# A change to a kernel

A Trainium2 kernel in raw Bass for eight cores. Each change is traced through the code before it is run; then its result is given, and at the end why.

## The inputs

From the reference program:

~~~python
D_MODEL = 1024
BATCH = 4
SEQ = 4096
DEPTH = 2
D_MIX = D_MODEL
N_MIXERS = 4
D_GROUP = D_MIX // N_MIXERS
HEADS_PER_MIXER = 4
HEAD_DIM = D_GROUP // HEADS_PER_MIXER
CHUNK = 128
CONF_KERNEL = 31
POOL_WINDOWS = (2, 4, 8, 16)
SHORT_KERNEL = 3
N_EXPERTS = 16
N_EXPERT_GROUPS = 4
EXPERTS_PER_GROUP = N_EXPERTS // N_EXPERT_GROUPS
TOP_K = 2
D_EXPERT = 512
D_IN_GMLP = 2 * D_GROUP
D_IN_CONF = 2 * D_GROUP
D_IN_POOL = D_GROUP
D_IN_SCONV = 3 * D_GROUP
D_IN = D_IN_GMLP + D_IN_CONF + D_IN_POOL + D_IN_SCONV
ALPHA = (2 * DEPTH) ** 0.25
BETA = (8 * DEPTH) ** -0.25
LN_EPS = 1e-5
RMS_EPS = 1e-6
kernel_name = "hybrid_gmlp_conformer_pool_shortconv_sharedrouter_moe"
def setup_inputs(seed: int = 0) -> dict:
    key = jax.random.key(seed)
    ks = jax.random.split(key, 24)
    L = DEPTH
    def nrm(k, shape, scale):
        return jax.random.normal(k, shape, jnp.float32) * scale
    return {
        "x": nrm(ks[0], (BATCH, SEQ, D_MODEL), 1.0),
        "w_in": nrm(ks[1], (L, D_MODEL, D_IN), D_MODEL ** -0.5),
        "gm_ln_g": 1.0 + nrm(ks[2], (L, D_GROUP), 0.02),
        "gm_ln_b": nrm(ks[3], (L, D_GROUP), 0.02),
        "gm_w_s": nrm(ks[4], (L, HEADS_PER_MIXER, CHUNK, CHUNK), CHUNK ** -0.5),
        "gm_b_s": 1.0 + nrm(ks[5], (L, HEADS_PER_MIXER, CHUNK), 0.02),
        "cf_dw_w": nrm(ks[6], (L, CONF_KERNEL, D_GROUP), CONF_KERNEL ** -0.5),
        "cf_dw_b": nrm(ks[7], (L, D_GROUP), 0.02),
        "cf_ln_g": 1.0 + nrm(ks[8], (L, D_GROUP), 0.02),
        "cf_ln_b": nrm(ks[9], (L, D_GROUP), 0.02),
        "cf_pw": nrm(ks[10], (L, D_GROUP, D_GROUP), D_GROUP ** -0.5),
        "pool_w": nrm(ks[11], (L, len(POOL_WINDOWS), HEAD_DIM, HEAD_DIM), HEAD_DIM ** -0.5),
        "pool_scale": 1.0 + nrm(ks[12], (L, D_GROUP), 0.02),
        "sc_w": nrm(ks[13], (L, SHORT_KERNEL, D_GROUP), SHORT_KERNEL ** -0.5),
        "mix_norm_g": 1.0 + nrm(ks[14], (L, D_MIX), 0.02),
        "w_o": nrm(ks[15], (L, D_MIX, D_MODEL), BETA * D_MIX ** -0.5),
        "ln1_g": 1.0 + nrm(ks[16], (L, D_MODEL), 0.02),
        "ln1_b": nrm(ks[17], (L, D_MODEL), 0.02),
        "router_w": nrm(ks[18], (D_MODEL, N_EXPERTS), D_MODEL ** -0.5),
        "router_b": nrm(ks[19], (N_EXPERTS,), 0.01),
        "exp_w_gate": nrm(ks[20], (L, N_EXPERTS, D_MODEL, D_EXPERT), D_MODEL ** -0.5),
        "exp_w_up": nrm(ks[21], (L, N_EXPERTS, D_MODEL, D_EXPERT), D_MODEL ** -0.5),
        "exp_w_down": nrm(ks[22], (L, N_EXPERTS, D_EXPERT, D_MODEL), BETA * D_EXPERT ** -0.5),
        "ln2_g": 1.0 + nrm(ks[23], (L, D_MODEL), 0.02),
        "ln2_b": nrm(jax.random.fold_in(ks[23], 1), (L, D_MODEL), 0.02),
    }
~~~

## The kernel

This version passes the check below. Parts that the changes do not touch are left out, as marked.

~~~python
from contextlib import ExitStack
import numpy as np
import concourse.bass as bass
import concourse.mybir as mybir
from concourse.bass_utils import run_bass_kernel_spmd
F32 = mybir.dt.float32
BF16 = mybir.dt.bfloat16
I32 = mybir.dt.int32
U32 = mybir.dt.uint32
ALU = mybir.AluOpType
AF = mybir.ActivationFunctionType
AX = mybir.AxisListType
_DSZ = {F32: 4, BF16: 2, I32: 4, U32: 4}
L = 2
D = 1024
NCORES = 8
SEQ = 4096
TM = 2048
HALO = 128
T = TM + HALO
NT = T // 128
NE = 16
DE = 512
NB = 512
ALPHA = float((2 * L) ** 0.25)
LN_EPS = 1e-5
RMS_EPS = 1e-6
BLOCKS = [(0, 128), (128, 512), (640, 512), (1152, 512), (1664, 384), (2048, 128)]
XW = D + 4
NQ = 24
# ... lines 31 to 33 left out
NROWS = TRASH0 + 128
NPP = 90
PP_DW = 0
PP_DWB = 62
PP_CLG = 64
PP_CLB = 66
PP_PSC = 68
PP_SCW = 70
PP_MG = 76
PP_BS = 82
PP_PG = 86
PAIRS = [(0, 1), (1, 2), (2, 3), (0, 2), (1, 3), (0, 3)]
# ... lines 46 to 48 left out
        def even(t):
            a, b, c = sorted(t)
            return b - a == c - b
        def perms(xs):
            if not xs:
                yield []
            for i in range(len(xs)):
                for rest in perms(xs[:i] + xs[i + 1:]):
                    yield [xs[i]] + rest
# ... lines 58 to 62 left out
POSA, POSB = _pair_positions()
PRE = (0, 1, 2, 5, 7, 9, 11, 13)
TICKS = 38
NPOS = 14
class Buf:
    def __init__(self, handle, dtype, whole):
        self.h = handle
        self.dtype = dtype
        self.whole = whole
        self.entries = {}
# ... lines 73 to 89 left out
    def __init__(self, pool):
        self.pool = pool
        self.seq = None
        self.first = None
        self.last = None
        self.slot = None
        self.left = 0
        self.hist = {}
    def __call__(self, f0=0, f1=None, p0=0, p1=None, fn=None, dt=None):
        pl = self.pool
        if f1 is None:
            f1 = pl.F
        if p1 is None:
            p1 = pl.P
        assert 0 <= f0 < f1 <= pl.F and 0 <= p0 < p1 <= pl.P, (pl.name, f0, f1, p0, p1)
        return Ref(self, p0, p1, f0, f1, fn)
class Ref:
    __slots__ = ("tile", "p0", "p1", "f0", "f1", "fn")
    def __init__(self, tile, p0, p1, f0, f1, fn):
        self.tile = tile
        self.p0 = p0
        self.p1 = p1
        self.f0 = f0
        self.f1 = f1
        self.fn = fn
    def v(self, fn):
        g = self.fn
        return Ref(self.tile, self.p0, self.p1, self.f0, self.f1, fn if g is None else (lambda ap: fn(g(ap))))
    @property
    def box(self):
        t = self.tile.pool
        if t.whole:
            return (0, t.P, 0, t.F * t.esz)
        return (self.p0, self.p1, self.f0 * t.esz, self.f1 * t.esz)
    @property
    def n(self):
        return self.f1 - self.f0
    @property
    def buf(self):
        return self.tile.pool.slots[self.tile.slot]
    @property
    def ap(self):
        a = self.buf.h[self.p0:self.p1, self.f0:self.f1]
        return a if self.fn is None else self.fn(a)
def _ov(a, b):
    return a[0] < b[1] and b[0] < a[1] and a[2] < b[3] and b[2] < a[3]
def _cov(o, i):
    return o[0] <= i[0] and i[1] <= o[1] and o[2] <= i[2] and i[3] <= o[3]
class Op:
    __slots__ = ("E", "fn", "w", "r", "dur", "idx", "npred", "succ", "ready", "kind", "nbytes", "newt", "tiles", "tab",
                 "end", "prio", "engs", "deps", "behind", "sk", "val", "lag")
class Eng:
    def __init__(self, name, eng):
        self.name = name
        self.e = eng
        self.ticket = 0
        self.seen = {}
LAT = 0.14
DMA_BW = {"sp": 0.26e6, "pool": 0.34e6}
DMA_LAT = 2.0
class Prog:
    def __init__(self, nc, st):
        self.nc = nc
        self.st = st
# ... lines 154 to 158 left out
        self.engs = [self.pe, self.act, self.dve, self.pool, self.sp]
        self.ops = []
        self.sems = {}
        for E in self.engs:
            self.sems[E.name] = st.enter_context(nc.semaphore("t_" + E.name))
# ... lines 164 to 166 left out
        for E, n in ((self.sp, 24), (self.pool, 24)):
            for k in range(n):
                key = "d_%s%d" % (E.name, k)
                self.sems[key] = st.enter_context(nc.semaphore(key))
# ... lines 171 to 175 left out
    def sbpool(self, name, n, F, dt=F32, P=128):
        p = Pool(name, P, F, dt)
        for k in range(n):
            h = self.st.enter_context(self.nc.sbuf_tensor("s_%s%d" % (name, k), [P, F], dt))
            p.slots.append(Buf(h, dt, False))
        p.free = [(0.0, k) for k in range(n)]
        return p
    def sb(self, name, F, dt=F32, P=128):
        return Tile(self.sbpool(name, 1, F, dt, P))
    def dram(self, name, parts):
        p = Pool(name, 1, parts, F32)
        p.slots.append(Buf(None, F32, False))
        p.free = [(0.0, 0)]
        return Tile(p)
    def add(self, E, fn, w=(), r=(), dur=0.1, kind="c", nbytes=0, tab=None, deps=()):
        o = Op()
        o.E = E
        o.fn = fn
# ... lines 194 to 256 left out
        for p, ts in pools.values():
# ... lines 258 to 268 left out
    def schedule(self):
# ... lines 270 to 280 left out
        while len(order) < n:
# ... lines 282 to 317 left out
            E = o.E
# ... lines 319 to 386 left out
    def stuck(self, ready):
        out = []
        for E in self.engs:
            for o in sorted(ready[E.name], key=lambda o: o.prio)[:2]:
                out.append((E.name, o.idx, [(t.pool.name, t.seq, t.pool.next_seq, len(t.pool.free)) for t in o.tiles
                                            if t.slot is None]))
        return out
    def region(self, fn, w, r, engs, dur=0.4, E=None):
        o = self.add(E or self.dve, fn, w, r, dur, "r")
        o.engs = engs
        return o
    def _wait(self, E, sk, val):
        if E.seen.get(sk, 0) >= val:
            return
        E.e.wait_ge(self.sems[sk], val)
        E.seen[sk] = val
    def emit(self, order):
        for o in order:
            E = o.E
# ... lines 406 to 429 left out
            if o.kind == "r":
                def wait(engs=o.engs, need=need):
                    for e in engs:
                        for sk, val in need.items():
                            if e.seen.get(sk, 0) < val:
                                e.e.wait_ge(self.sems[sk], val)
                ins = o.fn(wait)
            else:
                for sk, val in need.items():
                    self._wait(E, sk, val)
                ins = o.fn(E.e)
            if dma:
                self.dcount[key] += 16
                ins.then_inc(self.sems[key], 16)
                sk, val = key, self.dcount[key]
            else:
                E.ticket += 1
                ins.then_inc(self.sems[E.name], 1)
                sk, val = E.name, E.ticket
            o.sk, o.val = sk, val
# ... lines 450 to 461 left out
def build(n_layers=L, stop=None):
    nc = bass.Bass("TRN2", target_bir_lowering=False)
    def din(name, shape):
        return nc.dram_tensor(name, list(shape), F32, kind="ExternalInput").ap()
# ... lines 466 to 481 left out
    xs_d = nc.dram_tensor("xs_rows", [NROWS, XW], F32).ap()
    x1_d = nc.dram_tensor("x1_rows", [T, D], F32).ap()
    bw_d = nc.dram_tensor("bw", [L, NE, 3, 128, 2, 2080], BF16).ap()[..., 0:2048]
    out_d = nc.dram_tensor("out", [TM, D], F32, kind="ExternalOutput").ap()
    with ExitStack() as st:
        pg = Prog(nc, st)
        PE, ACT, DVE, POOL, SP = pg.pe, pg.act, pg.dve, pg.pool, pg.sp
        KP = pg.sbpool("k", 11, 4096, BF16)
        XP = pg.sbpool("x", 9, XW)
        FP = pg.sbpool("f", 15, 544)
        HP = pg.sbpool("h", 4, 544, BF16)
        BP = pg.sbpool("b", 2, 1024, BF16)
        TP = pg.sbpool("t", 1, 1024, BF16)
        XO = pg.sbpool("xo", 1, XW)
        GO = pg.sbpool("go", 1, 32)
        CHP = pg.sbpool("ch", 2, 64, BF16)
        GP = pg.sbpool("g", 5, 256)
        GB = pg.sbpool("gb", 2, 256, BF16)
        SMP = pg.sbpool("sm", 10, 32)
        LP = pg.sbpool("lp", 1, 2048)
        RP = pg.sbpool("r", 6, 96)
        RBP = pg.sbpool("rb", 2, 112, BF16)
        PSP = Pool("ps", 128, 512, F32, True)
        PSP.names = []
        for k in range(8):
            h = st.enter_context(nc.psum_tensor("ps%d" % k, [128, 512], F32))
            PSP.slots.append(Buf(h, F32, True))
        PSP.free = [(0.0, k) for k in range(8)]
        IXP = pg.sbpool("ix", 2, 32, U32)
        YP = pg.sbpool("y", 2, 2048, BF16)
        OUTD = pg.dram("outd", 40)
        XSD = pg.dram("xsd", 32)
        SOD = pg.dram("sod", 40)
        ZD = pg.dram("zd", 32)
        BWD = [pg.dram("bwd%d" % l, NE * 3) for l in range(L)]
        cst = pg.sb("cst", 352)
        hm = pg.sb("hm", 2)
        rbb = pg.sb("rbb", NE)
        identb = pg.sb("identb", 128, BF16)
        uppb = pg.sb("uppb", 128, BF16)
# ... lines 522 to 524 left out
        epsr = pg.sb("epsr", 1)
        rwb = pg.sb("rwb", 8 * NE, BF16)
        ppb = pg.sbpool("ppb", 2, NPP)
        bc3p = pg.sbpool("bc3", 1, 768)
        pwbp = pg.sbpool("pwb", 1, 512, BF16)
        pbdp = pg.sbpool("pbd", 1, 256, BF16)
        wmp = pg.sbpool("wm", 1, 512, BF16)
        cntp = pg.sbpool("cnt", 2, NQ)
        gcntp = pg.sbpool("gcnt", 2, 4)
        spm = pg.sb("spm", NT)
        ovi = pg.sbpool("ovi", L, 4, I32)
        nspi = pg.sbpool("nspi", L, 1, I32)
        iota17 = pg.sb("iota17", NT)
        mark = st.enter_context(nc.sbuf_tensor("s_mark", [1, 100 * L], BF16))
        marks = [0]
        rgi = pg.sb("rgi", 20, I32)
        slotf = pg.sb("slotf", NT)
        sloti = pg.sb("sloti", NT, I32)
        tokf = pg.sb("tokf", NQ)
        toki = pg.sb("toki", NQ, I32)
        valid = pg.sb("valid", NQ)
        bound = {n: nc.gpsimd.to_reg(n - 1) for n in (T, TM)}
        identf = cst(0, 128)
        maskT = cst(128, 256)
# ... lines 549 to 551 left out
        invw = lambda j, p0, p1: cst(296 + j, 297 + j, p0, p1)
        iota24 = cst(300, 300 + NQ)
        tokid = lambda i: cst(330 + i, 331 + i)
        ovb = cst(348, 352)
        def bank():
            return Tile(PSP)
        def b16(t, f0, f1):
            return t().v(lambda ap: ap.bitcast(BF16)[:, f0:f1])
        def cols(dst):
            return dst.n
        def mm(out, lhsT, rhs, start, stop, n=None, f32=False):
            n = n or rhs.n
            d = max(n, 200) / 2.2e3 * (4 if f32 else 1)
            pg.add(PE, lambda e: e.matmul(out.ap, lhsT.ap, rhs.ap, start=start, stop=stop), [out], [lhsT, rhs], d)
        def tr(out, in_):
            pg.add(PE, lambda e: e.transpose(out=out.ap, in_=in_.ap, identity=identb().ap), [out], [in_, identb()], 0.106)
        TABS = {AF.Ln: "le", AF.Exp: "le", AF.Silu: "si"}
        def act(out, in_, func, bias=None, scale=None, n=None):
            kw = {}
            if bias is not None:
                kw["bias"] = bias
            if scale is not None:
                kw["scale"] = scale
            rr = [in_] + [a for a in (bias, scale) if isinstance(a, Ref)]
            n = n or in_.n
            d = 0.2 + n * 0.00084 + 0.09 * (len(rr) - 1)
            pg.add(ACT, lambda e: e.activation(out=out.ap, in_=in_.ap, func=func,
                                               **{k: (a.ap if isinstance(a, Ref) else a) for k, a in kw.items()}),
                   [out], rr, d, tab=TABS.get(func))
        def val(s):
            return s.ap if isinstance(s, Ref) else s
        def dd(E, n, two):
            if E is POOL:
                return 0.15 + n * (0.0022 if two else 0.0013)
            return 0.13 + n * 0.0011
        def tt(E, out, a, b, op, n=None):
            pg.add(E, lambda e: e.tensor_tensor(out=out.ap, in0=a.ap, in1=b.ap, op=op), [out], [a, b],
                   dd(E, n or out.n, True))
        def ts(E, out, a, s1, op0, s2=None, op1=None, n=None):
            rr = [a] + [s for s in (s1, s2) if isinstance(s, Ref)]
            if op1 is None:
                fn = lambda e: e.tensor_scalar(out=out.ap, in0=a.ap, scalar1=val(s1), scalar2=None, op0=op0)
            else:
                fn = lambda e: e.tensor_scalar(out=out.ap, in0=a.ap, scalar1=val(s1), scalar2=val(s2), op0=op0, op1=op1)
            pg.add(E, fn, [out], rr, dd(E, n or out.n, False))
        def stt(out, a, s, b, op0, op1, n=None):
            rr = [a, b] + ([s] if isinstance(s, Ref) else [])
            pg.add(DVE, lambda e: e.scalar_tensor_tensor(out=out.ap, in0=a.ap, scalar=val(s), in1=b.ap, op0=op0, op1=op1),
                   [out], rr, dd(DVE, n or out.n, True) + 0.05)
        def cpy(E, out, in_, n=None):
            n = n or out.n
            if E is ACT:
                pg.add(E, lambda e: e.copy(out=out.ap, in_=in_.ap), [out], [in_], 0.2 + n * 0.00084)
            else:
                pg.add(E, lambda e: e.tensor_copy(out=out.ap, in_=in_.ap), [out], [in_], dd(E, n, False))
        def mset(E, out, v):
            pg.add(E, lambda e: e.memset(out.ap, v), [out], [], 0.1 + out.n * 0.001)
        def dma(E, out, in_, w, r, nbytes, deps=()):
            pg.add(E, lambda e: e.dma_start(out=val(out), in_=val(in_)), w, r, 1.0 if E is POOL else 0.08, "d", nbytes, deps=deps)
        def bns(out, in_, n=None):
            pg.add(DVE, lambda e: e.bn_stats(out=out.ap, in_=in_.ap), [out], [in_], 0.1 + (n or in_.n) * 0.00115)
        def bna(out, in_):
            pg.add(DVE, lambda e: e.bn_aggr(out=out.ap, in_=in_.ap), [out], [in_], 0.13)
        def rsum(out, in_, n):
            pg.add(DVE, lambda e: e.reduce_sum(out=out.ap, in_=in_.ap, axis=AX.X), [out], [in_], 0.07 + n * 0.00108)
        def rsq(out, in_, eps, scale=None):
            act(out, in_, AF.Ln, bias=eps, scale=scale)
            act(out, out, AF.Exp, scale=-0.5)
# ... lines 620 to 650 left out
        def newk():
            inuse[0] += 1
            return Tile(KP)
        def landed(k):
            return k is None or k in (copied[:-4] if ahead else copied)
        def drop(n, most=11):
            inuse[0] -= n
            while stream and stream[0] is not None and inuse[0] < most and landed(stream[0][0]):
                stream.pop(0)[1]()
        def halves(ap):
            return ap.rearrange("p (c n) -> p c n", c=2)
        def want_w_in(l, lw):
            lw.win = [None] * 4
            def piece(c):
                t = newk()
                dma(POOL, t().v(halves), halves(w_in_d[l, c]), [t()], [], 128 * 4096 * 4, deps=lw.odeps if c == 3 else ())
                t.load = pg.ops[-1]
                lw.win[c] = t
            for c in range(4):
                if l and c == 3:
                    stream.append(None)
                stream.append((None, lambda c=c: piece(c)))
        def want_w_o(l, lw):
            lw.wo = [None] * 2
            def piece(c):
                t = newk()
                dma(POOL, t().v(halves), halves(w_o_d[l, c]), [t()], lw.after, 128 * 4096 * 4, deps=lw.odeps)
                t.load = pg.ops[-1]
                lw.wo[c] = t
            for c in range(2):
                stream.append((None, lambda c=c: piece(c)))
        def expert_src(l, e, k):
            if k < 2:
                return halves, (wg_d, wu_d)[k][l, e].rearrange("(p c k) n -> p c (k n)", c=2, k=4)
            return halves, halves(wd_d[l, e])
        def copy_ahead(l, e, k):
            deps = pg.ops[-1:] + made[-3:-2]
            if l == 0:
                deps = deps + zeroed
            copied.append((l, e, k))
            v, src = expert_src(l, e, k)
            dma(POOL, bw_d[l, e, k], src, [BWD[l](e * 3 + k, e * 3 + k + 1)], [], 128 * 4096 * 6, deps=deps)
            made.append(pg.ops[-1])
# ... lines 694 to 696 left out
        def tick(l):
            ticks[0] += 1
            while ahead and (3 * len(PRE) - len(ahead)) * TICKS < ticks[0] * 3 * len(PRE):
                copy_ahead(l, *ahead.pop(0))
        def want_expert(l, lw, e):
            lw.ex[e] = [None] * 3
            def piece(k):
                t = newk()
                if e in PRE:
                    b_ = BWD[l](e * 3 + k, e * 3 + k + 1)
                    dma(SP, t().v(halves), bw_d[l, e, k], [t()], [b_], 128 * 4096 * 2)
                else:
                    v, src = expert_src(l, e, k)
                    dma(POOL, t().v(v), src, [t()], lw.after, 128 * 4096 * 4)
                lw.ex[e][k] = t
            for k in range(3):
                stream.append(((l, e, k) if e in PRE else None, lambda k=k: piece(k)))
        def load_params(l, lw, deps=()):
# ... lines 715 to 722 left out
            dma(SP, wst(0, 512), gmwT_d[l], [wst(0, 512)], [], 128 * 2048, deps=deps)
            dma(POOL, lw.pwb().v(lambda ap: ap.rearrange("p (k n) -> p k n", k=2)),
                cf_pw_d[l].rearrange("(k p) n -> p k n", p=128), [lw.pwb()], [], 256 * 1024, deps=deps)
            dma(POOL, lw.pbd().v(lambda ap: ap.rearrange("p (k n) -> p k n", k=2)),
                pbd_d[l].rearrange("(k p) n -> p k n", p=128), [lw.pbd()], [], 256 * 512, deps=deps)
            tt(DVE, lw.wm().v(lambda ap: ap.rearrange("p (h t) -> p h t", h=4)),
# ... lines 729 to 733 left out
        def load_lnp(l, which, after=()):
            t = Tile(LP)
            dma(SP, t(), lnp_d[l, :, which * 2048:(which + 1) * 2048], [t()], list(after), 128 * 8192)
            return t
        def load_diag(lw):
            lw.dg = [newk(), newk()]
            for j in range(2):
                for k in range(31):
                    c = PP_DW + j * 31 + k
                    o = lw.dg[j](k * 128, (k + 1) * 128)
                    if k % 2:
                        ts(POOL, o, identb(), lw.pp(c, c + 1), ALU.mult, 0.0, ALU.add)
                    else:
                        act(o, identb(), AF.Identity, scale=lw.pp(c, c + 1))
        rsem = [st.enter_context(nc.semaphore("rg%d" % k)) for k in range(17)]
        for a, c in zip(rsem, rsem[1:]):
            assert c.num == a.num + 1
        rswd = [st.enter_context(nc.semaphore("rw%d" % k)) for k in range(L)]
        osem = [[st.enter_context(nc.semaphore("og%d_%d" % (g, k))) for k in range(5)] for g in range(4 * L)]
        regs = [nc.alloc_registers("og%d" % k) for k in range(5)]
        ENGN = [E.name for E in pg.engs]
        def done(E=DVE):
            if E is SP:
                return E.e.nop()
            marks[0] += 1
            o = mark[0:1, marks[0] - 1:marks[0]]
            if E is ACT:
                return nc.scalar.copy(out=o, in_=onesb(0, 1, 0, 1).ap)
            return E.e.memset(o, 0.0)
        class Chain:
            def __init__(self, sems):
                self.sems = sems
                self.keys = [PE, ACT, DVE, "load", "store"]
                self.count = [0] * 5
                self.seen = {}
                self.hist = {}
            def wait(self, E, k):
                if k >= 0 and self.seen.get((E.name, k), 0) < self.count[k]:
                    E.e.wait_ge(self.sems[k], self.count[k])
                    self.seen[(E.name, k)] = self.count[k]
            def do(self, E, fn, w, r, d=None):
                need = {}
                for lst, wr in ((r, False), (w, True)):
                    for t in lst:
                        for (k, kw), v in self.hist.setdefault(id(t), {}).items():
                            if (wr or kw or t.pool.whole) and not (E is PE and self.keys[k] is PE):
                                need[k] = max(need.get(k, 0), v)
                for k, v in need.items():
                    if self.seen.get((E.name, k), 0) < v:
                        E.e.wait_ge(self.sems[k], v)
                        self.seen[(E.name, k)] = v
                k = self.keys.index(d or E)
                self.count[k] += 16 if d else 1
                ins = fn(E.e)
                ins.then_inc(self.sems[k], 16 if d else 1)
                for t in r:
                    self.hist[id(t)][(k, False)] = self.count[k]
                for t in w:
                    self.hist[id(t)] = {(k, True): self.count[k]}
        class Steps:
            def __init__(self):
                self.count = {}
                self.seen = {}
                self.hist = {}
                self.nd = 0
            def sem(self, k):
                if k in ENGN:
                    return rsem[ENGN.index(k)]
                return rsem[5 + k[1]]
            def wait(self, E, k, v):
                if self.seen.get((E.name, k), 0) < v:
                    E.e.wait_ge(self.sem(k), v)
                    self.seen[(E.name, k)] = v
            def do(self, E, fn, w, r, d=False):
                need = {}
                for lst, wr in ((r, False), (w, True)):
                    for t in lst:
                        t = t.tile if isinstance(t, Ref) else t
                        for (k, kw), v in self.hist.setdefault(id(t), {}).items():
                            if wr or kw or t.pool.whole:
                                need[k] = max(need.get(k, 0), v)
                for k, v in need.items():
                    if E is not PE or k != "pe":
                        self.wait(E, k, v)
                ins = fn(E.e)
                if d:
                    k = ("h", self.nd)
                    self.nd += 1
                    n = 16
                else:
                    k, n = E.name, 1
                self.count[k] = self.count.get(k, 0) + n
                ins.then_inc(self.sem(k), n)
                for t in r:
                    t = t.tile if isinstance(t, Ref) else t
                    self.hist[id(t)][(k, False)] = self.count[k]
                for t in w:
                    t = t.tile if isinstance(t, Ref) else t
                    self.hist[id(t)] = {(k, True): self.count[k]}
            def end(self, engs=None):
                engs = engs or pg.engs
                for E in engs:
                    for k, v in self.count.items():
                        self.wait(E, k, v)
                nc.multi_engine_barrier([E.e.engine for E in engs], sems_to_clear=range(rsem[0].num, rsem[-1].num + 1))
        def spill_region(l, lw, behind):
# ... lines 840 to 856 left out
            def body(wait):
                nc.regs_load(regs[4], nsp(0, 1, 0, 1).ap)
                with nc.If_cmp(regs[4], 0, "IS_GT"):
                    wait()
                    S = Steps()
                    S.do(DVE, lambda e: e.memset(off.ap, 0.0), [rt], [])
                    S.end()
                    with nc.Fori(0, T, 128) as i:
                        tile_body(i)
                    for t in range(NT):
                        store_body(t)
                return done()
            def pick(V, src, dst):
                V(lambda e: e.tensor_scalar(out=s2(8, 24).ap, in0=c16.ap, scalar1=ctr.ap, scalar2=None, op0=ALU.is_equal), [s2], [rt])
                V(lambda e: e.tensor_tensor(out=s2(8, 24).ap, in0=s2(8, 24).ap, in1=src.ap, op=ALU.mult), [s2], [s2, rt])
                V(lambda e: e.reduce_sum(out=dst.ap, in_=s2(8, 24).ap, axis=AX.X), [s2], [s2])
            def tile_body(i):
                S = Steps()
                S.do(SP, lambda e: e.dma_start(out=x().ap, in_=xs_d[bass.ds(i + SPILL0, 128), :]), [x], [], True)
                gt, t1 = rt(0, 16), rt(16, 40)
                V = lambda fn, w_, r_: S.do(DVE, fn, w_, r_)
# ... lines 878 to 902 left out
                with nc.Fori(0, NE) as ex:
# ... lines 904 to 908 left out
                    S = Steps()
                    V = lambda fn, w_, r_: S.do(DVE, fn, w_, r_)
# ... lines 911 to 914 left out
                S = Steps()
                V = lambda fn, w_, r_: S.do(DVE, fn, w_, r_)
# ... lines 917 to 928 left out
            def store_body(t):
                S = Steps()
                S.do(SP, lambda e: e.dma_start(out=x().ap, in_=xs_d[SPILL0 + t * 128:SPILL0 + (t + 1) * 128, :]), [x], [], True)
                V = lambda fn, w_, r_: S.do(DVE, fn, w_, r_)
# ... lines 933 to 937 left out
                for k, v in S.count.items():
                    S.wait(POOL, k, v)
                scatter_dma(l, x(0, D), rgi(16, 17))(POOL.e).then_inc(rswd[l], 16)
                for E in pg.engs:
                    E.e.wait_ge(rswd[l], 16 * (t + 1))
                S.end()
            def expert_body(ex, gt):
                S = Steps()
                V = lambda fn, w_, r_: S.do(DVE, fn, w_, r_)
                def load(t, src_of):
                    for c in range(2):
                        sf_ = stg[c]
                        i_ = sf_().ap.bitcast(F32)
                        src, dst = src_of(c, i_)
                        S.do(SP, lambda e, src=src, dst=dst: e.dma_start(out=dst, in_=src), [sf_], [], True)
                        o = t(c * 2048, (c + 1) * 2048)
                        if c:
                            S.do(ACT, lambda e, o=o, i_=i_: e.copy(out=o.ap, in_=i_), [t], [sf_])
                        else:
                            V(lambda e, o=o, i_=i_: e.tensor_copy(out=o.ap, in_=i_), [t], [sf_])
# ... lines 958 to 960 left out
                pick(V, gt, s2(4, 5))
                for bk, t in ((b0, ka), (b1, kb)):
                    for fc in range(4):
                        for kc in range(8):
                            S.do(PE, lambda e, bk=bk, t=t, fc=fc, kc=kc: e.matmul(
                                bk(fc * 128, fc * 128 + 128).ap, t(kc * 512 + fc * 128, kc * 512 + fc * 128 + 128).ap,
                                xt(kc * 128, kc * 128 + 128).ap, start=kc == 0, stop=kc == 7), [bk], [t, xt])
                S.do(ACT, lambda e: e.activation(out=sg(0, 512).ap, in_=b0().ap, func=AF.Silu), [sg], [b0])
                V(lambda e: e.tensor_tensor(out=hT(0, 512).ap, in0=sg(0, 512).ap, in1=b1().ap, op=ALU.mult), [hT], [sg, b1])
                load(kd, lambda c, dst: (wd_d[l][bass.ds(ex, 1), :, c * 2048:(c + 1) * 2048].rearrange("o p f -> p (o f)"), dst))
                for nh, bk in ((0, b2), (1, b3)):
                    for fc in range(4):
                        S.do(PE, lambda e, bk=bk, nh=nh, fc=fc: e.matmul(
                            bk().ap, hT(fc * 128, fc * 128 + 128).ap, kd(fc * 1024 + nh * 512, fc * 1024 + nh * 512 + 512).ap,
                            start=fc == 0, stop=fc == 3), [bk], [hT, kd])
                    V(lambda e, bk=bk, nh=nh: e.scalar_tensor_tensor(
                        out=x(nh * 512, nh * 512 + 512).ap, in0=bk().ap, scalar=s2(4, 5).ap, in1=x(nh * 512, nh * 512 + 512).ap,
                        op0=ALU.mult, op1=ALU.add), [x], [bk, s2, x])
                S.end()
            pg.region(body, w, r, pg.engs, 1.0)
            pg.ops[-1].behind = behind
        def group_overflow(l, lw, g):
            C = Chain(osem[l * 4 + g])
            xo, to, go = Tile(XO), Tile(TP), Tile(GO)
            hts = {}
            def part(fn, w, r, engs, E):
                def body(wait):
                    with nc.If_cmp(regs[g], 0, "IS_GT"):
                        wait()
                        fn()
                    return done(E)
                pg.region(body, [t if isinstance(t, Ref) else t() for t in w], r, engs, 0.25, E)
            def load():
                def fn():
                    C.do(SP, lambda e: e.dma_start(out=xo().ap, in_=xs_d[OV0 + g * 128:OV0 + (g + 1) * 128, :]), [xo], [], "load")
                part(fn, [xo], [XSD(), ZD()], [SP], SP)
                pg.ops[-1].lag = 8.0
            flat = {}
            def cast():
                xb = flat[0] = Tile(BP)
                def fn():
                    V = lambda f, w_, r_: C.do(DVE, f, w_, r_)
                    V(lambda e: e.tensor_scalar(out=xb().ap, in0=xo(0, D).ap, scalar1=1.0 / ALPHA, scalar2=None,
                                                op0=ALU.mult), [xb], [xo])
                part(fn, [xb], [xo(), XSD()], [DVE], DVE)
            def flip():
                xb, pt = flat[0], bank()
                def fn():
                    for kc in range(8):
                        C.do(PE, lambda e, kc=kc: e.transpose(
                            out=b16(pt, kc * 128, (kc + 1) * 128).ap,
                            in_=xb().ap.rearrange("p (m k) -> p k m", k=8)[:, kc, :], identity=identb().ap), [pt], [xb])
                part(fn, [pt], [xb(), identb()], [PE], DVE)
                pg.ops[-1].lag = 1.5
                def fn2():
                    C.do(DVE, lambda e: e.tensor_copy(out=to().ap, in_=b16(pt, 0, 1024).ap), [to], [pt])
                part(fn2, [to], [pt(), xb()], [DVE], DVE)
                def fn3():
                    V = lambda f, w_, r_: C.do(DVE, f, w_, r_)
                    V(lambda e: e.tensor_scalar(out=go(8, 14).ap, in0=cst(300 + 6 * g, 306 + 6 * g).ap,
                                                scalar1=xo(D + 3, D + 4).ap, scalar2=None, op0=ALU.is_equal), [go], [xo])
                    V(lambda e: e.memset(go(0, 4).ap, 0.0), [go], [])
                    for k, (a, c) in enumerate(PAIRS):
                        for ee, m in ((a, D), (c, D + 1)):
                            V(lambda e, ee=ee, m=m, k=k: e.scalar_tensor_tensor(
                                out=go(ee, ee + 1).ap, in0=go(8 + k, 9 + k).ap, scalar=xo(m, m + 1).ap,
                                in1=go(ee, ee + 1).ap, op0=ALU.mult, op1=ALU.add), [go], [xo, go])
                part(fn3, [go], [xo(), cst()], [DVE], DVE)
            def up(e4, w):
                wg, wu, _ = w
                b0, b1, sg = bank(), bank(), Tile(FP)
                hT = hts[e4] = Tile(HP)
                def fn():
                    for bk, t in ((b0, wg), (b1, wu)):
                        for fc in range(4):
                            for kc in range(8):
                                C.do(PE, lambda e, bk=bk, t=t, fc=fc, kc=kc: e.matmul(
                                    bk(fc * 128, fc * 128 + 128).ap, t(kc * 512 + fc * 128, kc * 512 + fc * 128 + 128).ap,
                                    to(kc * 128, kc * 128 + 128).ap, start=kc == 0, stop=kc == 7), [bk], [to])
                part(fn, [b0, b1], [wg(), wu(), to()], [PE], DVE)
                pg.ops[-1].lag = 4.0
                def fn2():
                    C.do(ACT, lambda e: e.activation(out=sg(0, 512).ap, in_=b0().ap, func=AF.Silu), [sg], [b0])
                    C.do(DVE, lambda e: e.tensor_tensor(out=hT(0, 512).ap, in0=sg(0, 512).ap, in1=b1().ap, op=ALU.mult),
                         [hT], [sg, b1])
                part(fn2, [sg, hT], [b0(), b1(), wg(), wu(), to()], [ACT, DVE], DVE)
            def down(e4, w):
                wd = w[2]
                hT = hts[e4]
                b0, b1 = bank(), bank()
                def fn():
                    for nh, bk in ((0, b0), (1, b1)):
                        for fc in range(4):
                            C.do(PE, lambda e, bk=bk, nh=nh, fc=fc: e.matmul(
                                bk().ap, hT(fc * 128, fc * 128 + 128).ap,
                                wd(fc * 1024 + nh * 512, fc * 1024 + nh * 512 + 512).ap,
                                start=fc == 0, stop=fc == 3), [bk], [hT])
                part(fn, [b0, b1], [wd(), hT()], [PE], DVE)
                pg.ops[-1].lag = 2.0
                def fn2():
                    for nh, bk in ((0, b0), (1, b1)):
                        C.do(DVE, lambda e, bk=bk, nh=nh: e.scalar_tensor_tensor(
                            out=xo(nh * 512, nh * 512 + 512).ap, in0=bk().ap, scalar=go(e4, e4 + 1).ap,
                            in1=xo(nh * 512, nh * 512 + 512).ap, op0=ALU.mult, op1=ALU.add), [xo], [bk, go, xo])
                part(fn2, [xo], [b0(), b1(), wd(), hT(), go()], [DVE], DVE)
            def store():
                def fn():
                    V = lambda f, w_, r_: C.do(DVE, f, w_, r_)
                    for c in range(2):
                        V(lambda e, c=c: e.bn_stats(out=go(8 + c * 6, 14 + c * 6).ap, in_=xo(c * 512, (c + 1) * 512).ap), [go], [xo])
                    V(lambda e: e.bn_aggr(out=go(20, 22).ap, in_=go(8, 20).ap), [go], [go])
                    V(lambda e: e.tensor_tensor(out=go(24, 25).ap, in0=lw.gcn(g, g + 1).ap, in1=iota_p.ap, op=ALU.is_gt), [go], [])
                    V(lambda e: e.scalar_tensor_tensor(out=go(25, 26).ap, in0=xo(D + 2, D + 3).ap, scalar=-60000.0,
                                                       in1=go(24, 25).ap, op0=ALU.add, op1=ALU.mult), [go], [xo, go])
                    V(lambda e: e.tensor_scalar(out=go(25, 26).ap, in0=go(25, 26).ap,
                                                scalar1=60000.0 + (0 if l == L - 1 else HALO), scalar2=None, op0=ALU.add), [go], [go])
                    V(lambda e: e.tensor_copy(out=go(26, 27).ap.bitcast(I32), in_=go(25, 26).ap), [go], [go])
                part(fn, [go], [xo(), cst(), lw.gcn()], [DVE], DVE)
                def fn1():
                    C.do(ACT, lambda e: e.activation(out=go(23, 24).ap, in_=go(21, 22).ap, func=AF.Ln, bias=epsl().ap), [go], [go])
                    C.do(ACT, lambda e: e.activation(out=go(23, 24).ap, in_=go(23, 24).ap, func=AF.Exp, scale=-0.5), [go], [go])
                part(fn1, [go(23, 24)], [go(8, 22), epsl()], [ACT], DVE)
                pg.ops[-1].lag = 4.0 if g < 3 else 0.5
                def fn2():
                    V = lambda f, w_, r_: C.do(DVE, f, w_, r_)
                    V(lambda e: e.scalar_tensor_tensor(out=xo(0, D).ap, in0=xo(0, D).ap, scalar=go(20, 21).ap,
                                                       in1=lw.ln2(0, D).ap, op0=ALU.subtract, op1=ALU.mult), [xo], [xo, go])
                    V(lambda e: e.scalar_tensor_tensor(out=xo(0, D).ap, in0=xo(0, D).ap, scalar=go(23, 24).ap,
                                                       in1=lw.ln2(D, 2 * D).ap, op0=ALU.mult, op1=ALU.add), [xo], [xo, go])
                part(fn2, [xo], [go(), lw.ln2()], [DVE], DVE)
                pg.ops[-1].lag = 3.0 if g < 3 else 0.0
                def fn3():
                    C.do(POOL, scatter_dma(l, xo(0, D), go(26, 27).v(lambda ap: ap.bitcast(I32))), [], [xo, go], "store")
                    C.wait(POOL, 4)
                part(fn3, [xo, go, (OUTD if l == L - 1 else SOD)(24 + g, 25 + g)], [ZD()], [POOL], POOL)
            return load, cast, flip, up, down, store
        def load_counts(l, lw):
            gi = lw.gi
            engs = pg.engs
            def body(wait):
                wait()
                for g in range(4):
                    nc.regs_load(regs[g], gi(g, g + 1, 0, 1).ap)
                return done()
            scat = [o for o in pg.ops if o.kind == "d" and o.E is POOL][-1]
            pg.region(body, [], [gi()], engs)
            pg.ops[-1].deps.append(scat)
        def load_x(l, i, deps):
            x = Tile(XP)
            if l == 0:
                dma(SP, x(0, D), x_d[i * 128:(i + 1) * 128, :], [x(0, D)], [], 128 * 4096, deps=deps)
            else:
                dma(SP, x(0, D), x1_d[i * 128:(i + 1) * 128, :], [x(0, D)], [SOD(), ZD()], 128 * 4096)
            return x
        def make_xT(l, b, xs):
            t0, nb = BLOCKS[b]
            xT = newk()
            for r, x in enumerate(xs):
                xb = Tile(BP)
                cpy(ACT, xb(), x(0, D))
                pt = bank()
                for kc in range(8):
                    tr(b16(pt, kc * 128, (kc + 1) * 128), xb().v(lambda ap, kc=kc: ap.rearrange("p (m k) -> p k m", k=8)[:, kc, :]))
                dst = xT(0, 8 * nb).v(lambda ap, r=r: ap.rearrange("p (k t) -> p k t", k=8)[:, :, r * 128:(r + 1) * 128])
                cpy(ACT, dst, b16(pt, 0, 1024).v(lambda ap: ap.rearrange("p (k t) -> p k t", k=8)), n=1024)
            return xT
        def win(lw, kc, c0, c1):
            t = lw.win[c0 // 512]
            c = c0 % 512
            return t(kc * 512 + c, kc * 512 + c + (c1 - c0))
        def zmm(lw, bk, xT, nb, col0):
            for kc in range(8):
                mm(bk(0, nb), win(lw, kc, col0, col0 + 128), xT(kc * nb, (kc + 1) * nb), kc == 0, kc == 7)
        def G_tile(lw, xT, nb, r, y):
            c0 = r * 128
# ... lines 1136 to 1168 left out
        def rms_group(lw, yf, nb, gcol, y, c0, sqscale=None):
            p = bank()
            for j in range(2):
                sq = Tile(FP)
                act(sq(0, nb), yf[j], AF.Square, scale=sqscale[j] if sqscale else None)
                mm(p(0, nb), ones(), sq(0, nb), j == 0, j == 1, f32=True)
            ve = Tile(FP)
            rsq(ve(0, nb), p(0, nb), epsr(), scale=1.0 / 256.0)
            for j in range(2):
                stt(y((c0 + j) * nb, (c0 + j + 1) * nb), yf[j], lw.pp(gcol + j, gcol + j + 1), ve(0, nb), ALU.mult, ALU.mult)
# ... lines 1179 to 1242 left out
        def P_section(lw, xT, nb, st_, y, first, state_only):
# ... lines 1244 to 1260 left out
            for j in range(2):
                z = zs[j]
                X = Tile(FP)
                Y = Tile(FP)
# ... lines 1265 to 1314 left out
        def ln_row(x, s, p):
            h = x(0, D)
            stt(h, h, s(12, 13), p(0, D), ALU.subtract, ALU.mult)
            stt(h, h, s(15, 16), p(D, 2 * D), ALU.mult, ALU.add)
        def ln_stats(x, s):
            for c in range(2):
                bns(s(c * 6, c * 6 + 6), x(c * 512, (c + 1) * 512))
            bna(s(12, 14), s(0, 12))
        def O_tile(lw, nb, r, ys, x):
            c0 = r * 128
            for nh in range(2):
                p = bank()
                for n, kc in enumerate((0, 1, 4, 5, 6, 7, 2, 3)):
                    y = ys[kc // 4]
                    k = kc % 4
                    mm(p(), y(k * nb + c0, k * nb + c0 + 128),
                       lw.wo[kc // 4]((kc % 4) * 1024 + nh * 512, (kc % 4) * 1024 + (nh + 1) * 512), n == 0, n == 7)
                h = x(nh * 512, (nh + 1) * 512)
                stt(h, h, ALPHA, p(), ALU.mult, ALU.add)
# ... lines 1334 to 1460 left out
        def load_pair(q):
            x = Tile(XP)
            dma(SP, x(), xs_d[q * 128:(q + 1) * 128, :], [x()], [XSD(), ZD()], 128 * XW * 4)
            return x
        def scatter_dma(l, x, ii):
            d_, n = (out_d, TM) if l == L - 1 else (x1_d, T)
            return lambda e: e.indirect_dma_start(
                out=d_[:, :], out_offset=bass.IndirectOffsetOnAxis(ap=ii.ap, axis=0), in_=x.ap, in_offset=None,
                bounds_check=bound[n], oob_is_err=False)
        def scatter_out(l, x, ii, w):
            pg.add(POOL, scatter_dma(l, x, ii), [w], [x, ii, ZD()], 1.2, "d", 128 * 4096)
        def moe_layer(l, lw, nx, more):
            last = l == L - 1
            xst = [newk() for _ in range(4)]
            def prep(g, ks, tiles):
                pos = POSA if g % 2 == 0 else POSB
                for k in ks:
# ... lines 1478 to 1486 left out
                    tiles[k] = x
            def expert(g, e4, tiles, w, between, inside, then):
                pos = POSA if g % 2 == 0 else POSB
                mine = sorted((pos[k], k) for k, pr in enumerate(PAIRS) if e4 in pr)
# ... lines 1491 to 1494 left out
                def down(n, k, at, pitch):
                    x = tiles[k]
                    gc = D + (0 if PAIRS[k][0] == e4 else 1)
                    for nh in range(2):
                        py = bank()
                        for fc in range(4):
                            mm(py(), hT(at + fc * pitch, at + fc * pitch + 128),
                               wd(fc * 1024 + nh * 512, fc * 1024 + nh * 512 + 512), fc == 0, fc == 3)
                        h = x(nh * 512, (nh + 1) * 512)
                        stt(h, py(), x(gc, gc + 1), h, ALU.mult, ALU.add)
# ... lines 1505 to 1611 left out
        def mixer_layer(l, lw):
# ... lines 1613 to 1622 left out
            for b, (t0, nb) in enumerate(BLOCKS):
# ... lines 1624 to 1675 left out
                if so:
                    continue
                lg = Tile(RP)
                for r in range(nt):
                    O_tile(lw, nb, r, ys, xs[r])
                    if b:
                        tick(l)
                if end:
                    drop(2, 7)
                for r in range(nt):
                    A_tile(lw, xs[r], lg, r)
                cnt, gcn = router(l, b, lg, xs, cnt, gcn)
            assert not ahead
            ts(DVE, valid(), cnt(), iota_p, ALU.is_gt)
            lw.gcn = gcn
            lw.gi = Tile(ovi)
            cpy(DVE, lw.gi(), gcn())
            s = Tile(SMP)
            rsum(s(0, 1), spm(), NT)
            p = bank()
            mm(p(0, 1), ones(), s(0, 1), True, True, f32=True)
            lw.nsp = Tile(nspi)
            cpy(DVE, lw.nsp(), p(0, 1))
        def YV(t, off):
            return lambda a, c: t(off + a, off + c)
        dma(POOL, rwb(), rw_d.rearrange("(p k) n -> p (k n)", k=8), [rwb()], [], 128 * 512)
        lws = [W() for _ in range(L)]
        for l, lw in enumerate(lws):
            lw.after = []
            lw.odeps = []
            lw.ex = [None] * NE
            want_w_in(l, lw)
            if l == 0:
                stream.append(None)
            want_w_o(l, lw)
            stream.append(None)
            for e in range(NE):
                want_expert(l, lw, e)
        for l, lw in enumerate(lws):
            nx = lws[l + 1] if l + 1 < L else None
            mixer_layer(l, lw)
            def more(l=l, nx=nx):
                if nx is not None:
                    load_params(l + 1, nx, pg.ops[-1:])
# ... lines 1720 to 1728 left out
_CACHE = {}
# ... lines 1730 to 1819 left out
~~~

## The check

Each version is built for the chip and then run in the instruction-level simulator with its race detector on. The run must end, and the outputs must be finite and agree with the reference within bounds. A version can fail by a data race, a semaphore race, a deadlock, NaN or inf, wrong values, a read of memory that it has not written, or a refusal by the build. The simulator fills memory that was never written with NaN and refuses most reads of bytes that still belong to an earlier tile.

## Change 1, to the kernel above

~~~diff
--- before.py
+++ after.py
@@ -532,10 +532,10 @@
         cntp = pg.sbpool("cnt", 2, NQ)
         gcntp = pg.sbpool("gcnt", 2, 4)
         spm = pg.sb("spm", NT)
-        ovi = pg.sbpool("ovi", L, 4, I32)
+        ovi = pg.sbpool("ovi", L, 4 + NE, I32)
         nspi = pg.sbpool("nspi", L, 1, I32)
         iota17 = pg.sb("iota17", NT)
-        mark = st.enter_context(nc.sbuf_tensor("s_mark", [1, 100 * L], BF16))
+        mark = st.enter_context(nc.sbuf_tensor("s_mark", [1, 64], BF16))
         marks = [0]
         rgi = pg.sb("rgi", 20, I32)
         slotf = pg.sb("slotf", NT)
@@ -750,13 +750,16 @@
             assert c.num == a.num + 1
         rswd = [st.enter_context(nc.semaphore("rw%d" % k)) for k in range(L)]
         osem = [[st.enter_context(nc.semaphore("og%d_%d" % (g, k))) for k in range(5)] for g in range(4 * L)]
+        esem = [st.enter_context(nc.semaphore("oe%d" % k)) for k in range(NE * L)]
         regs = [nc.alloc_registers("og%d" % k) for k in range(5)]
+        eregs = [nc.alloc_registers("oe%d" % k, engines=[E.e.engine for E in (PE, ACT, DVE)]) for k in range(NE)]
         ENGN = [E.name for E in pg.engs]
         def done(E=DVE):
             if E is SP:
                 return E.e.nop()
             marks[0] += 1
-            o = mark[0:1, marks[0] - 1:marks[0]]
+            k = marks[0] % 64
+            o = mark[0:1, k:k + 1]
             if E is ACT:
                 return nc.scalar.copy(out=o, in_=onesb(0, 1, 0, 1).ap)
             return E.e.memset(o, 0.0)
@@ -983,9 +986,9 @@
             C = Chain(osem[l * 4 + g])
             xo, to, go = Tile(XO), Tile(TP), Tile(GO)
             hts = {}
-            def part(fn, w, r, engs, E):
+            def part(fn, w, r, engs, E, reg=regs[g]):
                 def body(wait):
-                    with nc.If_cmp(regs[g], 0, "IS_GT"):
+                    with nc.If_cmp(reg, 0, "IS_GT"):
                         wait()
                         fn()
                     return done(E)
@@ -1030,39 +1033,45 @@
                 wg, wu, _ = w
                 b0, b1, sg = bank(), bank(), Tile(FP)
                 hT = hts[e4] = Tile(HP)
+                sem, reg = esem[l * NE + g * 4 + e4], eregs[g * 4 + e4]
                 def fn():
                     for bk, t in ((b0, wg), (b1, wu)):
                         for fc in range(4):
                             for kc in range(8):
-                                C.do(PE, lambda e, bk=bk, t=t, fc=fc, kc=kc: e.matmul(
+                                ins = nc.tensor.matmul(
                                     bk(fc * 128, fc * 128 + 128).ap, t(kc * 512 + fc * 128, kc * 512 + fc * 128 + 128).ap,
-                                    to(kc * 128, kc * 128 + 128).ap, start=kc == 0, stop=kc == 7), [bk], [to])
-                part(fn, [b0, b1], [wg(), wu(), to()], [PE], DVE)
+                                    to(kc * 128, kc * 128 + 128).ap, start=kc == 0, stop=kc == 7)
+                    ins.then_inc(sem, 1)
+                part(fn, [b0, b1], [wg(), wu(), to()], [PE], DVE, reg)
                 pg.ops[-1].lag = 4.0
                 def fn2():
-                    C.do(ACT, lambda e: e.activation(out=sg(0, 512).ap, in_=b0().ap, func=AF.Silu), [sg], [b0])
-                    C.do(DVE, lambda e: e.tensor_tensor(out=hT(0, 512).ap, in0=sg(0, 512).ap, in1=b1().ap, op=ALU.mult),
-                         [hT], [sg, b1])
-                part(fn2, [sg, hT], [b0(), b1(), wg(), wu(), to()], [ACT, DVE], DVE)
+                    nc.scalar.wait_ge(sem, 1)
+                    nc.scalar.activation(out=sg(0, 512).ap, in_=b0().ap, func=AF.Silu).then_inc(sem, 1)
+                    nc.vector.wait_ge(sem, 2)
+                    nc.vector.tensor_tensor(out=hT(0, 512).ap, in0=sg(0, 512).ap, in1=b1().ap, op=ALU.mult).then_inc(sem, 1)
+                part(fn2, [sg, hT], [b0(), b1(), wg(), wu(), to()], [ACT, DVE], DVE, reg)
             def down(e4, w):
                 wd = w[2]
                 hT = hts[e4]
                 b0, b1 = bank(), bank()
+                sem, reg = esem[l * NE + g * 4 + e4], eregs[g * 4 + e4]
                 def fn():
+                    nc.tensor.wait_ge(sem, 3)
                     for nh, bk in ((0, b0), (1, b1)):
                         for fc in range(4):
-                            C.do(PE, lambda e, bk=bk, nh=nh, fc=fc: e.matmul(
-                                bk().ap, hT(fc * 128, fc * 128 + 128).ap,
-                                wd(fc * 1024 + nh * 512, fc * 1024 + nh * 512 + 512).ap,
-                                start=fc == 0, stop=fc == 3), [bk], [hT])
-                part(fn, [b0, b1], [wd(), hT()], [PE], DVE)
+                            ins = nc.tensor.matmul(bk().ap, hT(fc * 128, fc * 128 + 128).ap,
+                                                   wd(fc * 1024 + nh * 512, fc * 1024 + nh * 512 + 512).ap,
+                                                   start=fc == 0, stop=fc == 3)
+                    ins.then_inc(sem, 1)
+                part(fn, [b0, b1], [wd(), hT()], [PE], DVE, reg)
                 pg.ops[-1].lag = 2.0
                 def fn2():
+                    nc.vector.wait_ge(sem, 4)
                     for nh, bk in ((0, b0), (1, b1)):
-                        C.do(DVE, lambda e, bk=bk, nh=nh: e.scalar_tensor_tensor(
+                        nc.vector.scalar_tensor_tensor(
                             out=xo(nh * 512, nh * 512 + 512).ap, in0=bk().ap, scalar=go(e4, e4 + 1).ap,
-                            in1=xo(nh * 512, nh * 512 + 512).ap, op0=ALU.mult, op1=ALU.add), [xo], [bk, go, xo])
-                part(fn2, [xo], [b0(), b1(), wd(), hT(), go()], [DVE], DVE)
+                            in1=xo(nh * 512, nh * 512 + 512).ap, op0=ALU.mult, op1=ALU.add)
+                part(fn2, [xo], [b0(), b1(), wd(), hT(), go()], [DVE], DVE, reg)
             def store():
                 def fn():
                     V = lambda f, w_, r_: C.do(DVE, f, w_, r_)
@@ -1101,6 +1110,8 @@
                 wait()
                 for g in range(4):
                     nc.regs_load(regs[g], gi(g, g + 1, 0, 1).ap)
+                for k in range(NE):
+                    nc.regs_load(eregs[k], gi(4 + k, 5 + k, 0, 1).ap)
                 return done()
             scat = [o for o in pg.ops if o.kind == "d" and o.E is POOL][-1]
             pg.region(body, [], [gi()], engs)
@@ -1689,7 +1700,16 @@
             ts(DVE, valid(), cnt(), iota_p, ALU.is_gt)
             lw.gcn = gcn
             lw.gi = Tile(ovi)
-            cpy(DVE, lw.gi(), gcn())
+            cpy(DVE, lw.gi(0, 4), gcn())
+            ov, oe = Tile(RP), Tile(RP)
+            ts(DVE, ov(0, NQ), cnt(), 128.0, ALU.subtract, 0.0, ALU.max)
+            by = lambda rf, f, k: rf.v(lambda ap: ap.rearrange("p (g f) -> p g f", f=f)[:, :, k])
+            for e4 in range(4):
+                a, c, d = [k for k, pr in enumerate(PAIRS) if e4 in pr]
+                o = by(oe(0, NE), 4, e4)
+                tt(DVE, o, by(ov(0, NQ), 6, a), by(ov(0, NQ), 6, c), ALU.add, n=4)
+                tt(DVE, o, o, by(ov(0, NQ), 6, d), ALU.add, n=4)
+            cpy(DVE, lw.gi(4, 4 + NE), oe(0, NE))
             s = Tile(SMP)
             rsum(s(0, 1), spm(), NT)
             p = bank()
~~~

### Trace

1. The hunks in diff order.
   - `ovi` grows from 4 to `4 + NE` = 20 int32 columns (L slots). `s_mark` shrinks from [1, 200] to [1, 64] BF16.
   - `esem` adds 32 semaphores. `eregs` adds 16 register sets on PE, ACT and DVE. `done` uses column `marks[0] % 64`.
   - `part` takes `reg`, default `regs[g]`.
   - `up` and `down` leave Chain `C` and use `esem[l * NE + g * 4 + e4]` with waits 1, 2, 3, 4, under `eregs[g * 4 + e4]`.
   - `load_counts` loads 16 more registers from `gi(4 + k, 5 + k, 0, 1)`.
   - `mixer_layer` builds `ov`, `oe` (RP tiles) and `gi(4, 20)`.

2. Space and resources. `ovi` grows 64 bytes in each of two slots, 128 in all. `s_mark` goes from 400 bytes to 128, so raw growth is negative. Printed semaphores: 5 + 48 + 17 + 2 + 40 + 32 = 144; lines 164 to 166 are left out. The Trainium skill's overview gives 256 per core. Registers become 21 on three engines; the Trainium skill does not say how many an engine has, so a small build risk stays.

3. The new arithmetic. `ts(DVE, ov(0, NQ), cnt(), 128.0, subtract, 0.0, max)` writes 24 of 96 columns. `by(ov(0, NQ), 6, a)` views p (g 6) at index a, giving [128, 4]; `by(oe(0, NE), 4, e4)` also gives [128, 4].
   - e4 = 0: pairs (0,1), (0,2), (0,3) are k = 0, 3, 5. e4 = 1: k = 0, 1, 4. e4 = 3: k = 2, 4, 5. Each yields three values, so the unpack holds.
   - The four trips write columns e4, 4+e4, 8+e4, 12+e4. All 16 are written before `cpy(DVE, lw.gi(4, 4 + NE), oe(0, NE))`. Column g*4+e4 matches `eregs[g * 4 + e4]`.
   - The operands are DVE, SBUF and fp32, and the copy to int32 is of small whole numbers. Legal.

4. Can a needed expert be skipped? An overflow row adds `go(e4)` only when its pair id in `xo(D + 3)` names a pair with e4, and then that pair's count exceeds 128, if `cnt` is the unclamped total. `router` is partly left out. `valid = cnt > iota_p` fits a replicated total. Spilled rows only enlarge `oe`, which costs work and not correctness. For a skipped expert `go(e4)` is zero on live rows, so omitting the stt leaves `xo` as it would be.

5. Could an expert register be positive with its group's at zero? `up` would then read an unwritten `to`. If `gcn` counts overflow of the group's six pairs, any positive pair makes it positive. The printed spill scheme (OV0 rows, then SPILL0) is consistent with this; its computation in `router` is left out.

6. Register loads. `load_counts` calls `wait()` outside any If, with `r` = `gi()`, whose box covers both `cpy` writes. The 16 loads stand in the same body as `regs[g]`, so any ordering that puts this region before `up` serves both sets. Each guarded body uses only PE, ACT and DVE, exactly the engines of `eregs`.

7. Semaphore values for one taken expert.
   - PE: 64 matmuls, last `.then_inc(sem, 1)` → 1. The TensorE page says matmuls complete in program order, so b0 and b1 are both finished.
   - ACT: `wait_ge(sem, 1)`, Silu → 2. DVE: `wait_ge(sem, 2)`, multiply → 3.
   - PE: `wait_ge(sem, 3)`, 8 matmuls, last → 4. DVE: `wait_ge(sem, 4)`.
   
   Each increment comes after the wait that sees the previous one, so no wait can be met by two different increments. All four regions share one register, so none runs without the others. Index 0 to 31 is used once each; no clear is needed. `C.count` no longer counts these instructions, so a skipped expert cannot leave a Chain wait short. That closes deadlock.

8. What did the removed `C.do` calls also wait for? First, PE reading `to`, written by DVE in flip's `fn2`. Chain gave a wait; now only `wait()` in `part` remains, with `to()` in `r`. Does that need carry a DVE ticket to PE? The region is listed with E = DVE, as is the writer, and `emit` is partly left out. The printed loop runs `for e in engs` and tests `e.seen`, so PE's own view decides. The region's `b0` may previously have been read by an ordinary DVE stt, a wait Chain never supplied, so same-E needs must reach PE. The ticket sits on the memset after the copy on the same FIFO engine, where the next op starts after the pipe drains.

9. Second, DVE after DVE. `down`'s stt reads `go(e4)` as a pointer scalar and `xo`; the Vector page warns that a [P,1] operand from the immediately preceding op is read stale without a wait. Here `go()` is in `r`, `xo` in `w`, and the done memset stands between writer and reader: an intervening DVE op, which that page says removes the effect. The two stt of one expert touch disjoint halves of `xo`. The next expert's stt, and `bn_stats` in `store`, follow a done memset and have `xo` in their lists.

10. Third, the DMA load of `xo`. `down` no longer goes through Chain's check of the "load" semaphore. `cast` runs `C.do` on DVE reading `xo` under `regs[g]`, with a wait of 16 earlier on that queue; this stands provided step 5 holds.

11. Release of storage. `up`'s `fn2` lists b0, b1, wg, wu, `to`; its done memset follows a DVE multiply that waited for 2. `down`'s `fn2` lists b0, b1, wd, hT, `go` and waited for 4. Later holders of banks and K slots wait on those tickets, and a skipped expert touched nothing. No bank conflict follows.

12. The wrap of `mark`. Dones per group: cast 1, flip 3, up 8, down 8, store 4, with load a nop: 24. Per layer 4 × 24 + 2 = 98, total 196 against 64 columns. In a plain order, POOL's memset at mark 25 meets DVE's at mark 89; POOL's at 73 meets DVE's at 9. Is that ordered?
   - DVE to POOL: `scatter_out` on POOL waits unconditionally for DVE results of later work.
   - POOL to DVE: when the next group overflows, SP's load waits for POOL's ticket through `xo`, and `cast` waits for the load. When it does not, the order comes through later POOL DMAs (non-PRE expert loads, scatters) that feed PE and SP, then DVE. That rests on POOL's memset finishing before a later DMA of its queue; no line states it, so a possible race stays, with 64 marks of distance.
   - DVE to DVE on one column is 64 marks apart, with DVE's own waits on its earlier tickets likely between. Nobody reads `mark`.

13. Weighing. No certain fault was found. The riskiest new access is PE reading `to` without Chain, closed by `to()` in the region's reads and `wait()` inside the If. Remaining doubts, in order: the reused `mark` columns between POOL and DVE, then the register count at build, then the unseen `gcn`. The forecast is a pass.

Verdict before the run: it passes the check (chance of passing: 76 in 100).

### Result

The version failed with a data race.

~~~text
RaceCondition: Single-core race (core 0)
WRITE(s_mark) without proper synchronization with prior op WRITE(s_mark) which is Pool instruction #158, but this WRITE is only synchronized with Pool instructions through #149.
Prior Instruction I-7244 :  PL Memset out=[dt.bfloat16@s_mark_set+25:[[64, 1], [1, 1]]] mode=Const constant=0  update:S[t_pool]++1
Current Instruction I-11579 : DVE Memset out=[dt.bfloat16@s_mark_set+25:[[64, 1], [1, 1]]] mode=Const constant=0  update:S[t_dve]++1
~~~

## Trying a fix

Step 12 of the trace found this fault. `s_mark_set+25` is the column shared by marks 25 and 89: Pool instruction #158 is the first's memset, I-11579 the second's on DVE, ordered only through #149. Pool's marks need columns that DVE never reuses.

~~~diff
--- before.py
+++ after.py
@@ -536,6 +536,6 @@
         nspi = pg.sbpool("nspi", L, 1, I32)
         iota17 = pg.sb("iota17", NT)
-        mark = st.enter_context(nc.sbuf_tensor("s_mark", [1, 64], BF16))
-        marks = [0]
+        mark = st.enter_context(nc.sbuf_tensor("s_mark", [1, 64 + 4 * L], BF16))
+        marks = [0, 0]
         rgi = pg.sb("rgi", 20, I32)
         slotf = pg.sb("slotf", NT)
@@ -758,6 +758,11 @@
             if E is SP:
                 return E.e.nop()
-            marks[0] += 1
-            k = marks[0] % 64
+            if E is DVE:
+                k = marks[0] % 64
+                marks[0] += 1
+            else:
+                k = 64 + marks[1]
+                marks[1] += 1
+                assert marks[1] <= 4 * L
             o = mark[0:1, k:k + 1]
             if E is ACT:
~~~

Every printed `done` call writes on DVE or POOL or is a nop on SP. DVE keeps 64 columns, reused only in its own queue; the 4 * L = 8 Pool marks get one column each. `s_mark` grows by 16 bytes to 144, still far below the original 400. DVE's reuse of columns before 25 drew no report. A fault hidden later in the run, perhaps in the new semaphore chain, is the main remaining risk. Chance of passing: 85 in 100.

The patched version passed the check.

The run confirms that Pool columns 64 to 71, written once each, end the reported race; the patched version was not run on a chip. This cures it without an added wait, and the change keeps its expert guards. The cause takes marks 25 and 89 from a plain order; the scheduler is partly left out, so this is a guess. Its "need columns" is too strong: an unconditional wait would also do.

## Why change 1 failed

The rule, from the message: another engine's write to the same bytes needs synchronization reaching the first write. Before the change each mark had its own column, so no second write existed. `mark` is in no region's `w` list, so the scheduler gave it no dependency. On a chip both store 0 in a cell that no printed line reads, so either order leaves the same result; only the checker objects.

The trace in hindsight. Step 12 found the pair, then weighed it away. It assumed that "later POOL DMAs" carry the order when groups do not overflow, and took comfort in "64 marks of distance". The printed `emit` shows that a DMA raises its own key, while only `ins.then_inc(self.sems[E.name], 1)` covers the memset; a later DMA's semaphore does not report the memset's completion. With `mark` in no list and `wait()` inside the If, nothing printed guaranteed a DVE wait. Step 13 then called PE's read of `to` the riskiest new access and forecast a pass, although step 12 had admitted that no line closed the `mark` pair.

Step 8 leaned on the pipe drain; the Trainium skill's VectorE page says the DRAIN is not a data-visibility fence. The patched version keeps that sequence. The counts of step 12 (24, 98, 196) and of step 2 (144 semaphores) are right.

To carry over. When a scratch tensor outside the dependency lists goes from one cell per write to reused cells, list which engine writes each cell on every wrap. Where two engines write one cell, either give each engine its own cells, as the patch does, or make sure that synchronization on every path orders the second write after the first, even if the value is never read.
